# A change to a kernel

A Trainium2 kernel in raw Bass. Each change is traced through the code before it is run; then its result is given, and at the end why.

## The inputs

From the reference program:

~~~python
D_MODEL = 1024
BATCH = 1
SEQ = 256
DEPTH = 4
N_MIXERS = 3
HEAD_DIM = 64
RMS_EPS = 1e-6
NSA_HEADS = 16
NSA_GROUPS = 4
NSA_REP = NSA_HEADS // NSA_GROUPS
NSA_KV = NSA_GROUPS * HEAD_DIM
CMP_BLOCK = 32
CMP_STRIDE = 16
CMP_HIDDEN = 256
SLC_BLOCK = 64
SLC_TOPK = 16
WINDOW = 512
WIN_QBLOCK = 128
NSA_Q_CHUNK = 64
NSA_IN = NSA_HEADS * HEAD_DIM + 6 * NSA_KV + 3 * NSA_HEADS
NSA_SPLITS = [NSA_HEADS * HEAD_DIM + i * NSA_KV for i in range(7)]
MOBA_HEADS = 16
MOBA_BLOCK = 256
MOBA_TOPK = 3
MOBA_Q_CHUNK = 32
CONV_WIDTH = 3
D_FF = -(-8 * D_MODEL // (3 * 256)) * 256
DEPTH_2 = 2
MEM_LEN = 256
N_MIXERS_2 = 2
N_LAYERS_A = (DEPTH_2 + 1) // 2
N_LAYERS_B = DEPTH_2 // 2
MEM_HEADS = 4
MEM_HEAD_DIM = 128
MEM_W = MEM_HEADS * MEM_HEAD_DIM
CHUNK = 128
A_WIDTH = D_MODEL
A_GROUPS = 8
A_GROUP_DIM = A_WIDTH // A_GROUPS
MLA_HEADS = 8
Q_LORA = 512
KV_LORA = 256
NOPE_DIM = 128
ROPE_DIM = 64
V_DIM = 128
QK_DIM = NOPE_DIM + ROPE_DIM
ROPE_BASE = 10000.0
Q_BLOCK = 128
def setup_inputs(seed=0):
    out = dict(first_inputs(seed))
    for name, value in second_inputs(seed + 1).items():
        if name != "x":
            out[name + "_2"] = value
    return out
def setup_inputs(seed=0):
    import zlib
    import numpy as np
    out = dict(_drawn_inputs(seed))
    spreads = {}
    factors = {'mem_norm_g_2': 3.344,
     'mem_qn_g_2': 4.887,
     'mem_kn_g_2': 3.466,
     'a_ln_b_2': 2.711,
     'b_q_norm_g_2': 3.79,
     'b_qn_g_2': 3.256,
     'b_kn_g_2': 5.362,
     'moe_b_group_2': 3.065,
     'moe_b_expert_2': 3.12}
    for name, (base, spread) in spreads.items():
        noise = np.random.default_rng([zlib.crc32(name.encode()), seed]).standard_normal(out[name].shape)
        drawn = base * np.exp(spread * noise) if base else spread * noise
        out[name] = __import__('jax').numpy.asarray(drawn.astype(out[name].dtype))
    for name, factor in factors.items():
        out[name] = (out[name] * factor).astype(out[name].dtype)
    return out
~~~

## The kernel

This version passes the check below. Parts that the changes do not touch are left out, as marked.

~~~python
import math
from contextlib import ExitStack
import concourse.bass as bass
import numpy as np
from concourse import mybir
from concourse.alu_op_type import AluOpType as ALU
F32 = mybir.dt.float32
F32R = mybir.dt.float32r
BF16 = mybir.dt.bfloat16
I32 = mybir.dt.int32
ACT = mybir.ActivationFunctionType
AX = mybir.AxisListType.X
P = 128
T = 2
S = T * P
D = 1024
KD = D // P
PIECE = 2048
# ... lines 19 to 21 left out
SLOTS = 512
# ... lines 23 to 32 left out
N_EXPERT = N_GROUP * PER_GROUP
WHOLE = 4
PER_TILE = (N_EXPERT - WHOLE) // 4
# ... lines 36 to 39 left out
class Tally:
    def __init__(self):
        self.piece = 0
        self.fill = 0
# ... lines 44 to 49 stand in the diff
        self.chunk_free = []
        self.norm = 0
# ... lines 52 to 66 left out
    def chunk_read(self, gelu):
        self.chunk += 1
        self.act_z += 2 if gelu else 1
        self.dve_z += 0 if gelu else 1
        self.chunk_free.append((self.act_z, self.dve_z))
def build(nc, a, out):
    ctx = ExitStack()
    with ctx:
# ... lines 75 to 78 left out
        bank = [ctx.enter_context(nc.psum_tensor(f"bank{i}", [P, 512], F32)) for i in range(8)]
# ... lines 80 to 88 left out
        xh = sb("xh", [P, 12, S], F32R)
        xl = sb("xl", [P, 12, S], F32R)
        at_qT = -(-nc.sbuf_base // 32) * 32
        qT = sb("qT", [P, 8, S])
        at_kT = -(-nc.sbuf_base // 32) * 32
        kT = sb("kT", [P, 16, S])
# ... lines 95 to 130 left out
        half = sb("half", [P, 32])
# ... lines 132 to 191 left out
        cg = sb("cg", [P, SLOTS // P, PER_TILE + 1])
# ... lines 193 to 223 left out
        act_z_read = sem("act_z_read")
        dve_z_read = sem("dve_z_read")
        fill_ready = sem("fill_ready")
        act_fill_read = sem("act_fill_read")
        dve_fill_read = sem("dve_fill_read")
# ... lines 229 to 295 left out
        conv_acc = sem("conv_acc")
# ... lines 297 to 324 left out
        picked = sem("picked")
        slots_gathered = sem("slots_gathered")
        slot_heads = sem("slot_heads")
        slot_tails = sem("slot_tails")
# ... lines 329 to 331 left out
        slot_weights = sem("slot_weights")
        slot_weights_copied = sem("slot_weights_copied")
# ... lines 334 to 345 left out
        def walk(e):
# ... lines 347 to 352 left out
            for i in range(4):
# ... lines 354 to 356 left out
                zdst = lambda t, c, w: z[:, t, c:c + w]
# ... lines 358 to 360 left out
                if i % 3 == 0:
# ... lines 362 to 380 left out
                    e["gemm_out"](a["nsa_w_out"][j], KD)
                elif i == 1:
                    e["gemm_in"](a["moba_w_in"][0], 0, KD, [(512 * c, 512) for c in range(4)], zdst)
                    e["moba_flips"](0)
                    e["gemm_in"](a["moba_w_in"][0], 0, KD, [(2048, 512)], zdst)
                    e["moba_flips"](1)
                    e["moba"](a["moba_w_in"][0], (2560, 512), zdst)
                    e["prep"](o_src, KD, None, "o")
# ... lines 389 to 400 stand in the diff
                         if not isinstance(u, int) else
# ... lines 402 to 493 left out
        def scale_pair(q):
            at, n, _ = q["scale"]
            return rsh[:, at:at + 8].rearrange("p (t n) -> p t n", t=T)[:, :, n]
        def scale_of(q, t):
            at, n, _ = q["scale"]
# ... lines 499 to 504 left out
        def heads_of_64(branch):
            jobs = []
            for n in range(16):
# ... lines 508 to 511 left out
                for t in range(T):
# ... lines 513 to 520 left out
                    jobs.append(dict(scale=None, terms=[(queries[:, t * P:(t + 1) * P], keys)], nk=nk, extra=extra, diag=t, head=n,
                                     v=vals, col=HD * side_of, dv=HD, out=o[:, t, n * HD:(n + 1) * HD],
                                     first=branch != 2,
# ... lines 524 to 534 left out
        def flips_of_pairs(src, col, dst, n, first=0):
# ... lines 536 to 554 left out
        def flips_conv():
            return ([(s, d, m, 1.0) for s, d, m in flips_of_pairs(z, 0, qT, 8)],
                    [(s, d, m, 1.0) for s, d, m in flips_of_pairs(z, D, kT, 8)])
# ... lines 558 to 572 left out
        width_of = []
# ... lines 574 to 579 left out
        def plan_in(w, k0, K, chunks, dst, gelu=False, back=1, defer=False, between=None, pick=None):
            kp = min(K, 4)
            width_of.extend(kp * width for _, width in chunks for _ in range(0, K, kp))
        def add_positions(engine, kind, j, between=lambda ins: None):
            for s in range(2):
# ... lines 585 to 592 left out
                if s == 0:
                    between(ins)
            return ins
        nothing = lambda *x, **y: None
# ... lines 597 to 603 stand in the diff
        raw_slot.extend(n % RING for n in range(len(raw_slot), len(width_of)))
        raw_turn = [raw_slot[:n + 1].count(raw_slot[n]) for n in range(len(raw_slot))]
# ... lines 606 to 609 left out
        def _(sp):
# ... lines 611 to 615 left out
            def gemm_in(w, k0, K, chunks, dst, gelu=False, back=1, defer=False, between=None, pick=None):
                kp = min(K, 4)
                m = kp // 2
                for c0, width in chunks:
                    for k in range(0, K, kp):
# ... lines 621 to 623 left out
                            src = pick(w)[:, k:k + kp]
                        else:
# ... lines 626 to 632 stand in the diff
                         [w[(k + i) * P:(k + i + 1) * P, :] for i in range(2)])
                    c.piece += 1
                c.h += 4
            def glu(units, up, down):
                def gate_up_piece(u, k0, slot):
                    to = raw[:, slot, :].rearrange("p (k g n) -> p k g n", k=4, g=2)
                    for w in range(2):
                        sp.dma_start(to[:, :, w, :], up(u, w, k0).rearrange("(k p) n -> p k n", p=P))\
                            .then_inc(piece_loaded[slot], 16)
# ... lines 642 to 704 left out
            def moe(i):
                expert = {0: 0}
                def gate_up_piece(n, half):
                    to = raw_at(c.piece).rearrange("p (w k n) -> p w k n", w=2, k=4)
                    rows = "(k p) n -> p k n" if n < WHOLE else "(p k) n -> p k n"
                    load(c.piece, [to[:, w, :, :] for w in range(2)],
                         [a[name][i, expert[n]].rearrange(rows, k=KD)[:, 4 * half:4 * half + 4, :]
                          for name in ("moe_w_gate_2", "moe_w_up_2")])
                    c.piece += 1
# ... lines 714 to 730 left out
            walk(plan | dict(setup=setup, prep=prep, gemm_in=gemm_in, gemm_out=gemm_out, glu=glu, nsa_compress=nsa_compress,
                             moba=lambda w, chunk, dst: gemm_in(w, 0, KD, [chunk], dst), final_norm=final_norm, moe=moe))
# ... lines 733 to 736 left out
        def _(pe):
# ... lines 738 to 757 left out
            def prep(src, K, gain, source, first=0):
# ... lines 759 to 762 left out
                elif source == "z":
                    pe.wait_ge(act_z_read, c.act_z)
                    pe.wait_ge(dve_z_read, c.dve_z)
# ... lines 766 to 777 left out
            def three(y, x0, x1, cols, start, stop):
                nc.tensor.matmul(y, x0, cols(head), start=start, stop=False)
                nc.tensor.matmul(y, x0, cols(tail), start=False, stop=False)
                return nc.tensor.matmul(y, x1, cols(head), start=False, stop=stop)
            def chunk_bank_free():
                if c.chunk >= 2:
                    act_n, dve_n = c.chunk_free[c.chunk - 2]
                    pe.wait_ge(act_z_read, act_n)
                    pe.wait_ge(dve_z_read, dve_n)
            def chunk_piece(k0, K, k, width):
# ... lines 788 to 791 left out
                for kk in range(kp):
                    x = k0 + k + kk
                    if x % 2 == 0:
                        pe.wait_ge(split_tail, c.split_base + x // 2 + 1)
# ... lines 796 to 803 left out
            def gemm_in(w, k0, K, chunks, dst, gelu=False, back=1, defer=False, between=None, pick=None):
                for c0, width in chunks:
                    chunk_bank_free()
                    for k in range(0, K, min(K, 4)):
                        chunk_piece(k0, K, k, width)
# ... lines 809 to 832 stand in the diff
                v0 = c.unit
                def gate_up_piece(k0, slot, first=4):
                    for kk in range(4):
                        for t in range(T):
                            ins = three(bank[first + t][:, :], xh[:, k0 + kk, t * P:(t + 1) * P],
                                        xl[:, k0 + kk, t * P:(t + 1) * P],
                                        lambda r: r[:, slot, kk * 512:(kk + 1) * 512], k0 + kk == 0, k0 + kk == KD - 1)
                    ins.then_inc(piece_used, 1)
# ... lines 841 to 847 left out
                def down_piece(slot, first, final):
                    order = [(j, t, hf) for j in range(2) for t in range(T) for hf in range(2)]
                    if final:
                        order = [(j, t, hf) for hf in range(2) for t in range(T) for j in range(2)]
# ... lines 852 to 864 left out
                for i in range(2):
                    pe.wait_ge(split_tail, c.split_base + 2 * i + 2)
# ... lines 867 to 894 left out
            def flips(todo):
                for blocks, dst, m, scale in todo:
                    four(blocks, m, c.flip_reader(act_fill_read, dve_fill_read)[1])
            def flips_copied():
                pe.wait_ge(act_fill_read, c.act_f)
                pe.wait_ge(dve_fill_read, c.dve_f)
# ... lines 901 to 961 left out
            def nsa_queries(j):
                act_n, dve_n = c.chunk_free[c.chunk - 2]
# ... lines 964 to 966 left out
                pe.wait_ge(act_z_read, c.act_z)
                pe.wait_ge(dve_z_read, c.dve_z)
# ... lines 969 to 989 left out
            def nsa(j):
                act_n, dve_n = c.chunk_free[c.chunk - 2]
                pe.wait_ge(act_z_read, act_n)
                pe.wait_ge(dve_z_read, dve_n)
                pe.wait_ge(cmp_kv_copied, j + 1)
                def chunks_read():
                    pe.wait_ge(act_z_read, c.act_z)
                    pe.wait_ge(dve_z_read, c.dve_z)
# ... lines 998 to 1025 left out
            def moba_flips(f):
                act_n, dve_n = c.chunk_free[c.chunk - 2]
                pe.wait_ge(act_z_read, act_n)
                pe.wait_ge(dve_z_read, dve_n)
                flips(flips_moba()[f])
            def moba(w, chunk, dst):
                pe.wait_ge(act_z_read, c.act_z)
                pe.wait_ge(dve_z_read, c.dve_z)
                def values_piece(k):
                    return lambda: chunk_piece(0, KD, k, chunk[1])
                def values_in():
                    c.chunk_read(False)
                    pe.wait_ge(act_z_read, c.act_z)
                    pe.wait_ge(dve_z_read, c.dve_z)
                attend("moba", heads_of_64(None), {1: values_piece(0), 2: values_piece(4), 8: values_in})
            def conv_product(half):
                pass
# ... lines 1043 to 1058 stand in the diff
            def gmlp_values():
                pass
            def gmlp_queries():
                pe.wait_ge(act_z_read, c.act_z)
                pe.wait_ge(dve_z_read, c.dve_z)
                flips(flips_memq(2048, None))
# ... lines 1065 to 1073 left out
            def gmlp():
                act_n, dve_n = c.chunk_free[c.chunk - 2]
                pe.wait_ge(act_z_read, act_n)
                pe.wait_ge(dve_z_read, dve_n)
                def chunks_read():
                    pe.wait_ge(act_z_read, c.act_z)
                    pe.wait_ge(dve_z_read, c.dve_z)
# ... lines 1081 to 1087 left out
            def mla_queries(f):
                if f:
                    pe.wait_ge(keys_scaled, f)
                    if f == 2:
                        act_n, dve_n = c.chunk_free[c.chunk - 2]
                        pe.wait_ge(act_z_read, act_n)
                        pe.wait_ge(dve_z_read, dve_n)
                    flips(flips_mla()[f - 1])
            def mla_flips(f):
                if f == 0:
                    act_n, dve_n = c.chunk_free[c.chunk - 2]
                    pe.wait_ge(act_z_read, act_n)
                    pe.wait_ge(dve_z_read, dve_n)
# ... lines 1101 to 1104 left out
            def mla():
                pe.wait_ge(act_z_read, c.act_z)
                pe.wait_ge(dve_z_read, c.dve_z)
                attend("mla", heads_of_mla() + scores_of_memory(7))
            def moe(i):
                v0, c0 = c.unit, c.piece
                y0 = 8 * i
                def logits():
                    pe.wait_ge(router_split, 1)
                    for k in range(KD):
                        pe.wait_ge(split_tail, c.split_base + k // 2 + 1)
# ... lines 1116 to 1146 left out
                    nc.tensor.matmul(bank[7][:, 352:384], turn_rows, unit_hot, start=True, stop=True).then_inc(bases_spread, 1)
                def gather(k):
# ... lines 1149 to 1154 stand in the diff
                    ins.then_inc(slots_gathered, 1)
                def turn_pick():
# ... lines 1157 to 1160 left out
                            ins = nc.tensor.transpose(bank[2 + s // 2][:, at:at + P], pick[:, t, s * P:(s + 1) * P].bitcast(F32),
                                                      ident[:, :])
# ... lines 1163 to 1169 stand in the diff
                            nc.tensor.matmul(bank[7][:, n * s:n * s + n], pick[:, t, s * P:(s + 1) * P].bitcast(F32),
                                             cw[:, 0, t, :], start=(t == 0), stop=False)
                            ins = nc.tensor.matmul(bank[7][:, n * s:n * s + n], pick_two[t][:, s * P:(s + 1) * P].bitcast(F32),
                                                   cw[:, 1, t, :], start=False, stop=(t == T - 1))
                    ins.then_inc(slot_weights, 1)
                def gate_up_piece(n, half, beside={}):
                    pe.wait_ge(tail_made, c.piece + 1)
                    r = c.piece % RING
                    for kk in range(4):
                        k = 4 * half + kk
                        if n == WHOLE:
                            pe.wait_ge(slot_tails, KD * i + k + 1)
                        for s in tiles_of(n):
                            x0, x1 = (xh, xl) if n < WHOLE else (slot_xh, slot_xl)
                            ins = three(bank[gate_up_bank(n) + spot(n, s)][:, :].rearrange("p (w n) -> p w n", w=2),
                                        x0[:, k, s * P:(s + 1) * P], x1[:, k, s * P:(s + 1) * P],
                                        lambda x: x[:, r, :].rearrange("p (w k n) -> p k w n", w=2, k=4)[:, kk],
                                        k == 0, k == KD - 1)
                        if kk == 3:
                            ins.then_inc(piece_used, 1)
                        if kk in beside:
                            beside[kk]()
                    c.piece += 1
                def flip(n):
                    if n < WHOLE:
# ... lines 1195 to 1197 left out
                                ins = nc.tensor.transpose(bank[6][:, j * S + t * P:j * S + (t + 1) * P],
                                                          actb[:, t, j * P:(j + 1) * P], ident[:, :])
# ... lines 1200 to 1207 stand in the diff
                                                      ident[:, :])
                        ins.then_inc(gatedT, 1)
                def down_piece(n, beside=None):
                    pe.wait_ge(gated_tail, 2 * v0 + jobs_before(n + 1))
                    pe.wait_ge(tail_made, c.piece + 1)
                    if n == WHOLE:
# ... lines 1214 to 1240 left out
                def scatter():
# ... lines 1242 to 1249 left out
                    for hf in range(2):
                        pe.wait_ge(y_tail, y0 + 7 + hf)
# ... lines 1252 to 1262 left out
                for n in range(1, N_EXPERT):
                    if n > 1:
                        pe.wait_ge(gated, 2 * v0 + jobs_before(n if n <= WHOLE else n - 1))
                    gate_up_piece(n, 0, {1: lambda: gather(3)} if n == 3 else {})
                    if n > 1:
# ... lines 1268 to 1276 stand in the diff
                        down_piece(n - 1, (lambda: gather(4 * (n - 2) + 2)) if n in (2, 3) else None)
                    if n == 3:
                        gather(7)
# ... lines 1280 to 1288 left out
            walk(dict(setup=setup, late_setup=late_setup, prep=prep, stats=stats, gemm_in=gemm_in, gemm_out=gemm_out, glu=glu,
# ... lines 1290 to 1292 left out
                      conv=conv, final_norm=final_norm,
# ... lines 1294 to 1297 left out
        def _(act):
            c = Tally()
            def make_head(n, width):
                act.wait_ge(piece_loaded[raw_slot[n]], 32 * raw_turn[n])
                wait(act, piece_used, n - RING + 1)
                nc.scalar.activation(head[:, n % RING, 0:width], raw_at(n)[:, 0:width], ACT.Copy).then_inc(head_made, 1)
# ... lines 1304 to 1312 left out
            def load_table(func):
                nc.scalar.activation(table[:, c.tables:c.tables + 1], half[:, 0:1], func)
                c.tables += 1
            def setup():
# ... lines 1317 to 1323 left out
                nc.scalar.activation(gT[:, 0:EARLY], bank[0][:, 0:EARLY], ACT.Copy).then_inc(gains_ready, 1)
                act.wait_ge(gains_ready, 1)
            def late_setup():
                act.wait_ge(gains_banked, 2)
                nc.scalar.activation(gT[:, EARLY:124], bank[7][:, EARLY:124], ACT.Copy)
                nc.scalar.activation(rT[:, 0:88], bank[7][:, 128:216], ACT.Copy).then_inc(gains_ready, 1)
                act.wait_ge(small_loaded, 16 * 13)
                nc.scalar.activation(wrh, wr[:, :, :, :], ACT.Copy).then_inc(router_heads, 1)
# ... lines 1332 to 1364 left out
            def chunk_out(norm, chunk, dst, gelu):
# ... lines 1366 to 1369 left out
                for t in range(T if gelu else 1):
                    r = T * norm + t
                    y = dst(t, c0, width)
                    nc.scalar.activation(y, as_dst(bank[pair + t][:, 0:width], y), ACT.Gelu if gelu else ACT.Copy, scale=rstd[:, r:r + 1]).then_inc(act_z_read, 1)
                c.chunk_read(gelu)
            def gemm_in(w, k0, K, chunks, dst, gelu=False, back=1, defer=False, between=None, pick=None):
                kp = min(K, 4)
                for c0, width in chunks:
                    for k in range(0, K, kp):
# ... lines 1379 to 1381 left out
                        else:
                            step()
# ... lines 1384 to 1392 stand in the diff
            def glu(units, up, down):
                v0 = c.unit
                r = T * (c.norm - 1)
                def silu(u, first=4):
                    for t in range(T):
                        nc.scalar.activation(sil[:, t, :], bank[first + t][:, 0:FF], ACT.Silu,
                                             scale=rstd[:, r + t:r + t + 1]).then_inc(silu_done, 1)
                def gated_heads(v):
                    for t in range(T):
                        act.wait_ge(gatedT, 2 * v + (t + 1))
                        nc.scalar.activation(ah[:, :, t * P:(t + 1) * P],
                                             bank[6 + t][:, 0:2 * P].rearrange("p (j s) -> p j s", j=2),
                                             ACT.Copy).then_inc(gated_head, 1)
                def head_of(u, m):
                    act.wait_ge(piece_loaded[m % RING], 32 * u + 32 * (m // RING + 1))
                    act.wait_ge(piece_used, 3 * u + (m - RING + 1))
                    nc.scalar.activation(head[:, m % RING, :], raw[:, m % RING, :], ACT.Copy).then_inc(head_made, 1)
# ... lines 1410 to 1432 left out
            def flips(todo):
                for blocks, dst, m, scale in todo:
                    who, _ = c.flip_reader(act_fill_read, dve_fill_read)
                    if who == "act":
                        act.wait_ge(fill_ready, c.fill + 1)
                        b = bank[4 + c.at][0:m, :]
                        for y, k in copies_of(dst, scale):
                            ins = nc.scalar.activation(y, b.rearrange("p (k s) -> p k s", s=y.shape[-1]), ACT.Copy, scale=k)
                        ins.then_inc(act_fill_read, 1)
                    c.fill += 1
                    c.at = (c.at + 1) % 4
            def attend(part, jobs, beside={}):
                units = units_of(jobs)
                for i in range(len(units) + 3):
# ... lines 1447 to 1461 left out
                    if 2 <= i < len(units) + 2:
# ... lines 1463 to 1465 left out
                        nc.scalar.activation(probsT_of(u)[:, 0:w], bank[4 + u % 2][:, 0:w], ACT.Copy).then_inc(probT_copied, 1)
# ... lines 1467 to 1510 left out
            def nsa(j):
                act.wait_ge(act_z_read, c.act_z)
                act.wait_ge(dve_z_read, c.dve_z)
# ... lines 1514 to 1528 left out
            def moba_flips(f):
# ... lines 1530 to 1532 left out
                if f == 0:
                    load_table(ACT.Exp)
            def moba(w, chunk, dst):
                def values_out():
                    chunk_out(c.norm - 1, chunk, dst, False)
                attend("moba", heads_of_64(None), {1: step, 2: step, 3: values_out})
            def conv_product(half):
# ... lines 1540 to 1552 stand in the diff
                pass
            def gmlp_queries():
                act.wait_ge(act_z_read, c.act_z)
                act.wait_ge(dve_z_read, c.dve_z)
                flips(flips_memq(2048, qkg[:, 0:1]))
# ... lines 1558 to 1573 left out
            def mla_key_squares(f):
                act.wait_ge(act_z_read, c.act_z)
                act.wait_ge(dve_z_read, c.dve_z)
# ... lines 1577 to 1584 left out
            def mla_queries(f):
                if f:
                    flips(flips_mla()[f - 1])
                act.wait_ge(act_z_read, c.act_z)
                act.wait_ge(dve_z_read, c.dve_z)
# ... lines 1590 to 1613 left out
            def moe(i):
# ... lines 1615 to 1627 left out
                def gated_heads(n):
# ... lines 1629 to 1632 left out
                    else:
                        b = spot(n, 0)
                        nc.scalar.activation(ah[:, :, b * P:(b + 1) * P],
                                             bank[6 + b][:, 0:2 * P].rearrange("p (j s) -> p j s", j=2),
                                             ACT.Copy).then_inc(gated_head, 1)
                def y_heads(s):
                    last = last_of(s)
                    act.wait_ge(piece_used, c0 + 3 * last + 5 if last < N_EXPERT - 1 else c0 + 3 * N_EXPERT)
                    for hf in range(2):
                        nc.scalar.activation(rows_of(row_h, xh, s)[:, hf * 512:(hf + 1) * 512],
                                             bank[2 * (s % 2) + hf][:, :], ACT.Copy).then_inc(y_head, 1)
                act.wait_ge(router_sums, i + 1)
                nc.scalar.activation(lgT[0:72, :], bank[0][0:72, 0:S], ACT.Copy).then_inc(router_copied, 1)
                make_head(c0 + 2, PIECE)
                act.wait_ge(router_shifted, 2 * i + 1)
                nc.scalar.activation(rt[:, 1, :, 0:4], rt[:, 0, :, 0:4], ACT.Exp).then_inc(router_exp, 1)
                for t in range(T):
                    nc.scalar.activation(row_h[:, t, :, :], h[:, t, :].rearrange("q (p k) -> q k p", k=KD), ACT.Copy)\
# ... lines 1651 to 1656 stand in the diff
                make_head(c0 + 3, PIECE)
                make_head(c0 + 4, PIECE)
# ... lines 1659 to 1664 stand in the diff
                        slot_head(3)
                    elif n == last_of(0) - 1:
                        act.wait_ge(pick_turned, i + 1)
                        for s in range(2):
                            ins = nc.scalar.activation(pickT[:, 2 * s:2 * s + 2, :],
                                                       bank[2 + s][:, :].rearrange("p (s n) -> p s n", s=2), ACT.Copy)
                        ins.then_inc(pick_copied, 1)
                    elif n - 2 >= WHOLE and tile_of(n - 2) < tile_of(n - 1):
                        y_heads(tile_of(n - 2))
# ... lines 1674 to 1687 stand in the diff
                    if n in (2, 3):
                        slot_head(4 * (n - 2) + 2)
# ... lines 1690 to 1697 left out
            walk(dict(setup=setup, late_setup=late_setup, prep=prep, stats=stats, gemm_in=gemm_in, gemm_out=gemm_out, glu=glu,
# ... lines 1699 to 1701 left out
                      conv=conv, final_norm=final_norm,
# ... lines 1703 to 1706 left out
        def _(dve):
# ... lines 1708 to 1762 left out
            def prep(src, K, gain, source, first=0):
                if not first:
                    c.at = 0
                for f in range(first // 2 % 6, first // 2 % 6 + K // 2):
                    b = bank[4 + c.at]
                    dve.wait_ge(split_head, c.split + 1)
# ... lines 1769 to 1790 left out
            def chunk_out(norm, chunk, dst):
# ... lines 1792 to 1796 left out
                nc.vector.tensor_scalar(y, as_dst(bank[2 * (c.chunk % 2) + 1][:, 0:width], y), rstd[:, r:r + 1], None, ALU.mult).then_inc(dve_z_read, 1)
                c.chunk_read(False)
            def gemm_in(w, k0, K, chunks, dst, gelu=False, back=1, defer=False, between=None, pick=None):
# ... lines 1800 to 1813 left out
            def add_residual():
                for hf in range(2):
                    for t in range(T):
                        if 2 * hf + t < 3:
                            c.outputs += 1
                            dve.wait_ge(output_ready, c.outputs)
                        else:
                            dve.wait_ge(piece_used, c.piece)
# ... lines 1822 to 1830 stand in the diff
                r = T * (c.norm - 1)
                def gate_unit(u, first=4):
                    for t in range(T):
                        k = rstd[:, r + t:r + t + 1]
                        dve.wait_ge(silu_done, 2 * u + (2 * v0 + t + 1))
                        nc.vector.scalar_tensor_tensor(actb[:, t, :], bank[first + t][:, FF:2 * FF], k, sil[:, t, :],
# ... lines 1837 to 1869 left out
            def flips(todo):
                for blocks, dst, m, scale in todo:
                    who, _ = c.flip_reader(act_fill_read, dve_fill_read)
                    if who == "dve":
                        dve.wait_ge(fill_ready, c.fill + 1)
                        b = bank[4 + c.at][0:m, :]
                        for y, k in copies_of(dst, scale):
                            ins = nc.vector.tensor_scalar(y, b.rearrange("p (k s) -> p k s", s=y.shape[-1]), k, None, ALU.mult)
                        ins.then_inc(dve_fill_read, 1)
                    c.fill += 1
                    c.at = (c.at + 1) % 4
# ... lines 1881 to 2026 left out
            def moba(w, chunk, dst):
# ... lines 2028 to 2030 left out
            def conv_product(half):
                dve.wait_ge(act_z_read, c.act_z)
                dve.wait_ge(dve_z_read, c.dve_z)
                x, u = (z[:, :, at + 512 * half:at + 512 * half + 512] for at in (D, 2 * D))
                nc.vector.tensor_tensor(x, x, u, ALU.mult).then_inc(conv_in, 1)
            def conv_taps(half):
                flips(flips_conv()[1][2 * half:2 * half + 2])
                dve.wait_ge(act_fill_read, c.act_f)
                dve.wait_ge(dve_fill_read, c.dve_f)
                four = range(4 * half, 4 * half + 4)
                w = lambda i, k: rT[:, R_CONV + 8 * i + k:R_CONV + 8 * i + k + 1]
                for k in four:
                    ins = nc.vector.tensor_scalar(kT[:, 8 + k, :], kT[:, k, :], w(2, k), None, ALU.mult)
                link(ins)
                for i in (1, 2):
                    for k in four:
# ... lines 2047 to 2063 stand in the diff
                dve.wait_ge(rstd_ready, c.norm)
                dve.wait_ge(wide_loaded, 48)
# ... lines 2066 to 2070 left out
            def gmlp_norms():
                flips(flips_mixing())
                dve.wait_ge(act_z_read, c.act_z)
# ... lines 2074 to 2099 left out
            def gmlp_mixing():
                dve.wait_ge(act_z_read, c.act_z)
                dve.wait_ge(mixed, 1)
                mix(range(0, 4))
            def gmlp():
                def mix_rest():
                    dve.wait_ge(act_z_read, c.act_z)
# ... lines 2107 to 2395 left out
            walk(dict(setup=setup, late_setup=late_setup, prep=prep, stats=stats, gemm_in=gemm_in, gemm_out=gemm_out, glu=glu,
# ... lines 2397 to 2399 left out
                      conv=conv, final_norm=final_norm,
# ... lines 2401 to 2404 left out
        def _(pool):
# ... lines 2406 to 2495 left out
            def stats(src, width):
                n = T * c.norm
                pool.wait_ge(variance, c.norm + 1)
                nc.gpsimd.tensor_tensor(rstd[:, n:n + T], var[:, n:n + T], half[:, 0:T], ALU.pow).then_inc(rstd_ready, 1)
                c.norm += 1
            def head_rms(n):
                c.heads += 1
                pool.wait_ge(head_var, c.heads)
                nc.gpsimd.tensor_tensor(rsh[:, 0:T * n], varh[:, 0:T * n], half[:, 0:T * n], ALU.pow).then_inc(head_rstd, 1)
            def count_flips(n):
                for _ in range(n):
                    c.flip_reader(act_fill_read, dve_fill_read)
# ... lines 2508 to 2511 left out
            def gemm_in(w, k0, K, chunks, dst, gelu=False, back=1, defer=False, between=None, pick=None):
# ... lines 2513 to 2516 left out
            def double(j, chunk, kinds):
                act_n, dve_n = c.chunk_free[chunk]
                pool.wait_ge(act_z_read, act_n)
                pool.wait_ge(dve_z_read, dve_n)
# ... lines 2521 to 2526 left out
            def nsa_blocks(j):
# ... lines 2528 to 2530 left out
                pool.wait_ge(dve_fill_read, c.dve_f)
# ... lines 2532 to 2536 left out
            def gmlp_norms():
                count_flips(2)
                pool.wait_ge(act_fill_read, c.act_f)
                pool.wait_ge(dve_fill_read, c.dve_f)
# ... lines 2541 to 2543 left out
                nc.gpsimd.tensor_tensor(lnr[:, :], lnr[:, :], half[:, 0:T], ALU.pow).then_inc(ln_rstd, 1)
# ... lines 2545 to 2547 left out
            def mla():
                for at, n in ((24, 4), (32, 4), (8, 4), (16, 4), (0, MEM_H)):
                    c.heads += 1
                    pool.wait_ge(head_var, c.heads)
                    nc.gpsimd.tensor_tensor(rsh[:, at:at + T * n], varh[:, at:at + T * n], half[:, 0:T * n], ALU.pow)\
                        .then_inc(head_rstd, 1)
            def moe(i):
                pool.wait_ge(h_ready, c.h)
# ... lines 2556 to 2569 stand in the diff
    from concourse.bass_utils import run_bass_kernel_spmd as _run
    nc = _bacc.Bacc("TRN2", target_bir_lowering=False, num_devices=1)
# ... lines 2572 to 2580 left out
~~~

## The check

Each version is built for the chip and then run in the instruction-level simulator with its race detector on. The run must end, and the outputs must be finite and agree with the reference within bounds. A version can fail by a data race, a semaphore race, a deadlock, NaN or inf, wrong values, a read of memory that it has not written, or a refusal by the build. The simulator fills memory that was never written with NaN and refuses most reads of bytes that still belong to an earlier tile.

## Change 1, to the kernel above

~~~diff
--- before.py
+++ after.py
@@ -44,6 +44,7 @@
         self.at = 0
         self.readers = [[]] * 4
         self.split = 0
+        self.out_base = 0
         self.split_base = 0
         self.turn = self.act_f = self.dve_f = 0
         self.chunk = self.act_z = self.dve_z = 0
@@ -389,12 +390,11 @@
                     e["gemm_out"](a["moba_w_out"][0], KD)
                 else:
                     for cols, then, half in (((1024, 2048), "conv_product", 0), ((1536,), "conv_taps", 0),
-                                             ((2560,), "conv_product", 1), ((0,), "conv_taps", 1), ((512,), None, 0)):
+                                             ((2560,), "conv_product", 1), ((0,), "conv_taps", 1)):
                         e["gemm_in"](a["conv_w_in"][0], 0, KD, [(c, 512) for c in cols], zdst)
-                        if then:
-                            e[then](half)
-                    e["conv"]()
-                    e["gemm_out"](a["conv_w_out"][0], KD)
+                        e[then](half)
+                    e["gemm_in"](a["conv_w_in"][0], 0, KD, [(512, 512)], zdst, between=lambda: e["conv"](0))
+                    e["gemm_out"](a["conv_w_out"][0], KD, first=8, between=lambda: e["conv"](1))
                 e["prep"](h_src, KD, G_FFN + 8 * i, "h")
                 e["stats"](lambda t: h[:, t, :], D)
                 e["glu"](11, lambda u, w, k0: a[("ffn_w_gate", "ffn_w_up")[w]][i, k0 * P:(k0 + 4) * P, bass.ds(u * FF, FF)]
@@ -597,7 +597,7 @@
         plan = dict.fromkeys(("setup", "late_setup", "prep", "stats", "norm_memory_keys", "memory_keys", "nsa_blocks",
                               "nsa_split", "nsa_compress", "nsa_gelu", "nsa_queries", "nsa_hidden", "nsa_keys_values", "nsa", "moba_flips", "conv_product", "conv_taps", "conv", "final_norm", "gmlp_norms", "gmlp_queries",
                               "gmlp_values", "gmlp_mixing", "gmlp", "mla_key_rope", "mla_key_squares", "mla_queries", "mla_flips", "mla"), nothing)
-        walk(plan | dict(gemm_in=plan_in, gemm_out=lambda w, K: width_of.extend([PIECE] * (K // 2)),
+        walk(plan | dict(gemm_in=plan_in, gemm_out=lambda w, K, **_: width_of.extend([PIECE] * (K // 2)),
                          glu=lambda units, *x: width_of.extend([PIECE] * (3 * units)),
                          nsa_compress=lambda j: width_of.extend([PIECE] * 4), moe=plan_moe,
                          moba=lambda w, chunk, dst: plan_in(w, 0, KD, [chunk], dst)))
@@ -626,7 +626,7 @@
                             src = w.rearrange("(k p) n -> p k n", p=P)[:, k:k + kp, c0:c0 + width]
                         load(c.piece, [slot[:, 0:m], slot[:, m:kp]], [src[:, 0:m], src[:, m:kp]])
                         c.piece += 1
-            def gemm_out(w, K):
+            def gemm_out(w, K, first=0, between=None):
                 for k in range(0, K, 2):
                     slot = raw_at(c.piece).rearrange("p (k n) -> p k n", k=2)
                     load(c.piece, [slot[:, i, :] for i in range(2)],
@@ -809,24 +809,36 @@
                         if between and not k:
                             between()
                     c.chunk_read(gelu)
-            def gemm_out(w, K):
+            def gemm_out(w, K, first=0, between=None):
+                if between:
+                    c.split_base = c.out_base
                 for k in range(0, K, 2):
                     pe.wait_ge(split_tail, c.split_base + k // 2 + 1)
                     pe.wait_ge(tail_made, c.piece + 1)
                     s = c.piece % RING
                     final = k == K - 2
                     order = [(kk, t, hf) for kk in range(2) for t in range(T) for hf in range(2)]
+                    late = None
                     if final:
                         order = [(kk, t, hf) for hf in range(2) for t in range(T) for kk in range(2)]
+                    elif between and not k:
+                        late = (c.chunk - 1) % 2
+                        order = [(kk, t, hf) for t in (1 - late, late) for kk in range(2) for hf in range(2)]
                     for i, (kk, t, hf) in enumerate(order):
-                        ins = three(bank[2 * t + hf][:, :], xh[:, k + kk, t * P:(t + 1) * P],
-                                    xl[:, k + kk, t * P:(t + 1) * P],
+                        if t == late and i == 4:
+                            pe.wait_ge(act_z_read, c.act_z)
+                            pe.wait_ge(dve_z_read, c.dve_z)
+                        x = (first + k + kk) % 12
+                        ins = three(bank[2 * t + hf][:, :], xh[:, x, t * P:(t + 1) * P],
+                                    xl[:, x, t * P:(t + 1) * P],
                                     lambda r: r[:, s, kk * 1024 + hf * 512:kk * 1024 + hf * 512 + 512],
                                     k + kk == 0, k + kk == K - 1)
                         if final and kk == 1 and i < 7:
                             ins.then_inc(output_ready, 1)
                     ins.then_inc(piece_used, 1)
                     c.piece += 1
+                    if between and not k:
+                        between()
                 c.h += 4
                 c.halves = True
             def glu(units, up, down):
@@ -1043,16 +1055,17 @@
             def conv_taps(half):
                 pe.wait_ge(conv_in, half + 1)
                 flips(flips_conv()[1][2 * half:2 * half + 2])
-            def conv():
-                act_n, dve_n = c.chunk_free[c.chunk - 2]
-                pe.wait_ge(act_z_read, act_n)
-                pe.wait_ge(dve_z_read, dve_n)
-                flips(flips_conv()[0][0:2])
-                pe.wait_ge(act_z_read, c.act_z)
-                pe.wait_ge(dve_z_read, c.dve_z)
-                flips(flips_conv()[0][2:4])
-                c.split_base = c.split
-                c.split += 4
+            def conv(half):
+                if half:
+                    pe.wait_ge(act_z_read, c.act_z)
+                    pe.wait_ge(dve_z_read, c.dve_z)
+                else:
+                    act_n, dve_n = c.chunk_free[c.chunk - 1]
+                    pe.wait_ge(act_z_read, act_n)
+                    pe.wait_ge(dve_z_read, dve_n)
+                    c.out_base = c.split
+                flips(flips_conv()[0][2 * half:2 * half + 2])
+                c.split += 2
             def gmlp_norms():
                 pe.wait_ge(ws_loaded, 16)
                 flips(flips_mixing())
@@ -1149,6 +1162,7 @@
                     pe.wait_ge(picked, i + 1)
                     pe.wait_ge(row_tails, T * (i + 1))
                     wait(pe, slot_tails, KD * i + k)
+                    pe.wait_ge(slot_weights_copied, i + 1)
                     for t in range(T):
                         nc.tensor.matmul(bank[7][:, :], row_h[:, t, k, :], pick[:, t, :], start=(t == 0), stop=False)
                         ins = nc.tensor.matmul(bank[7][:, :], row_l[:, t, k, :], pick[:, t, :], start=False, stop=(t == T - 1))
@@ -1163,7 +1177,7 @@
                     ins.then_inc(pick_turned, 1)
                 def weights_of_slots():
                     pe.wait_ge(weights_ready, i + 1)
-                    pe.wait_ge(slot_tails, KD * (i + 1))
+                    pe.wait_ge(picked, i + 1)
                     n = PER_TILE + 1
                     for s in range(4):
                         for t in range(T):
@@ -1200,8 +1214,6 @@
                         ins.then_inc(gatedT, 2)
                     else:
                         b = spot(n, 0)
-                        if n == WHOLE + 1:
-                            pe.wait_ge(slot_weights_copied, i + 1)
                         pe.wait_ge(gated, 2 * v0 + jobs_before(n) + 1)
                         for j in range(2):
                             ins = nc.tensor.transpose(bank[6 + b][:, j * P:(j + 1) * P], actb[:, b, j * P:(j + 1) * P],
@@ -1268,9 +1280,9 @@
                         flip(n - 1)
                     if n in (2, 3):
                         gather(4 * (n - 2))
-                    elif n == WHOLE:
+                    gate_up_piece(n, 1, {1: lambda: gather(4 * (n - 2) + 1)} if n in (2, 3) else {})
+                    if n == 1:
                         weights_of_slots()
-                    gate_up_piece(n, 1, {1: lambda: gather(4 * (n - 2) + 1)} if n in (2, 3) else {})
                     if n == last_of(0) - 2:
                         turn_pick()
                     if n > 1:
@@ -1384,9 +1396,11 @@
                         if between and not k:
                             between()
                     chunk_out(c.norm - back, (c0, width), dst, gelu)
-            def gemm_out(w, K):
+            def gemm_out(w, K, first=0, between=None):
                 for k in range(0, K, 2):
                     step()
+                    if between and not k:
+                        between()
                 c.h += 4
             def final_norm():
                 c.h += 2
@@ -1540,13 +1554,14 @@
                 pass
             def conv_taps(half):
                 flips(flips_conv()[1][2 * half:2 * half + 2])
-            def conv():
-                flips(flips_conv()[0])
-                for f in range(4):
+            def conv(half):
+                flips(flips_conv()[0][2 * half:2 * half + 2])
+                for f in range(2 * half, 2 * half + 2):
                     act.wait_ge(conv_acc, f + 1)
-                    nc.scalar.activation(xh[:, 2 * f:2 * f + 2, :], kT[:, 8 + 2 * f:10 + 2 * f, :], ACT.Copy)\
+                    x = (2 * f + 8) % 12
+                    nc.scalar.activation(xh[:, x:x + 2, :], kT[:, 8 + 2 * f:10 + 2 * f, :], ACT.Copy)\
                         .then_inc(split_head, 1)
-                c.split += 4
+                    c.split += 1
             def gmlp_norms():
                 flips(flips_mixing())
             def gmlp_values():
@@ -1651,6 +1666,7 @@
                         .then_inc(row_heads, 1)
                 act.wait_ge(router_shifted, 2 * i + 2)
                 nc.scalar.activation(r1[:, 5, :], r1[:, 4, :], ACT.Exp).then_inc(router_exp, 1)
+                load_table(ACT.Silu)
                 act.wait_ge(rstd_ready, c.norm)
                 silu(0)
                 gated_heads(0)
@@ -1659,6 +1675,9 @@
                 make_head(c0 + 5, PIECE)
                 make_head(c0 + 6, PIECE)
                 silu(1)
+                act.wait_ge(slot_weights, i + 1)
+                nc.scalar.activation(cg[:, :, :], bank[7][:, 0:4 * (PER_TILE + 1)].rearrange("p (s n) -> p s n", s=4), ACT.Copy)\
+                    .then_inc(slot_weights_copied, 1)
                 for n in range(2, N_EXPERT):
                     make_head(c0 + 3 * n + 1, PIECE)
                     if n == 3:
@@ -1674,14 +1693,11 @@
                     gated_heads(n - 1)
                     if n in (2, 3):
                         slot_head(4 * (n - 2))
-                    elif n == WHOLE:
-                        act.wait_ge(slot_weights, i + 1)
-                        nc.scalar.activation(cg[:, :, :], bank[7][:, 0:4 * (PER_TILE + 1)].rearrange("p (s n) -> p s n", s=4), ACT.Copy)\
-                            .then_inc(slot_weights_copied, 1)
-                        act.wait_ge(slot_weights_copied, i + 1)
                     make_head(c0 + 3 * n + 2, PIECE)
                     if n in (2, 3):
                         slot_head(4 * (n - 2) + 1)
+                    elif n == WHOLE:
+                        act.wait_ge(slot_weights_copied, i + 1)
                     silu(n)
                     if c0 + 3 * n + 3 < len(width_of):
                         make_head(c0 + 3 * n + 3, width_of[c0 + 3 * n + 3])
@@ -1822,9 +1838,11 @@
                         x = h[:, t, hf * 512:(hf + 1) * 512]
                         nc.vector.tensor_tensor(x, x, bank[2 * t + hf][:, :], ALU.add).then_inc(h_ready, 1)
                 c.h += 4
-            def gemm_out(w, K):
+            def gemm_out(w, K, first=0, between=None):
                 for k in range(0, K, 2):
                     step()
+                    if between and not k:
+                        between()
                 add_residual()
             def glu(units, up, down):
                 v0 = c.unit
@@ -2047,17 +2065,18 @@
                         y = kT[:, 8 + k, i:S]
                         ins = nc.vector.scalar_tensor_tensor(y, kT[:, k, 0:S - i], w(2 - i, k), y, ALU.mult, ALU.add)
                     link(ins)
-            def conv():
-                flips(flips_conv()[0])
+            def conv(half):
+                flips(flips_conv()[0][2 * half:2 * half + 2])
                 dve.wait_ge(act_fill_read, c.act_f)
                 dve.wait_ge(dve_fill_read, c.dve_f)
-                for f in range(4):
+                for f in range(2 * half, 2 * half + 2):
                     y = kT[:, 8 + 2 * f:10 + 2 * f, :]
                     nc.vector.tensor_tensor(y, y, qT[:, 2 * f:2 * f + 2, :], ALU.mult).then_inc(conv_acc, 1)
-                for f in range(4):
+                for f in range(2 * half, 2 * half + 2):
                     y = kT[:, 8 + 2 * f:10 + 2 * f, :]
+                    x = (2 * f + 8) % 12
                     dve.wait_ge(split_head, c.split + 1)
-                    nc.vector.tensor_tensor(xl[:, 2 * f:2 * f + 2, :], y, xh[:, 2 * f:2 * f + 2, :].bitcast(F32),
+                    nc.vector.tensor_tensor(xl[:, x:x + 2, :], y, xh[:, x:x + 2, :].bitcast(F32),
                                             ALU.subtract).then_inc(split_tail, 1)
                     c.split += 1
             def final_norm():
@@ -2556,14 +2575,16 @@
                 nc.gpsimd.iota(slot_of, pattern=[[1, SLOTS]], base=0, channel_multiplier=0,
                                allow_small_or_imprecise_dtypes=True).then_inc(slots_numbered, 1)
                 c.h += 4
-            def residual(*x):
+            def residual(*x, first=0, between=None):
+                if between:
+                    between()
                 c.h += 4
             def final_norm():
                 c.h += 2
             walk(plan | dict(setup=setup, stats=stats, gemm_in=gemm_in, gemm_out=residual, glu=residual, final_norm=final_norm, moe=moe,
                              norm_memory_keys=norm_memory_keys, memory_keys=memory_keys, nsa_blocks=nsa_blocks, nsa_queries=lambda j: count_flips(5),
                              nsa_hidden=nsa_hidden, moba_flips=lambda f: count_flips((6, 2)[f]),
-                             moba=lambda w, chunk, dst: c.chunk_read(False), conv_taps=lambda half: count_flips(2), conv=lambda: count_flips(4),
+                             moba=lambda w, chunk, dst: c.chunk_read(False), conv_taps=lambda half: count_flips(2), conv=lambda half: count_flips(2),
                              gmlp_norms=gmlp_norms, gmlp_queries=gmlp_queries, mla=mla))
 def kernel(**inputs):
     import concourse.bacc as _bacc
~~~

### Trace

1. The hunks in order.
- `Tally`: adds `out_base`, a host-side count.
- `walk`: the column-512 chunk carries `conv(0)` as its `between`, and `gemm_out` gets `first=8` and `conv(1)`.
- Plan and SP: signatures only; piece widths are unchanged.
- PE `gemm_out`: split base, xh/xl index `(first+k+kk)%12`, order of the first piece over banks 0-3, waits on `act_z_read` and `dve_z_read`, then `between`.
- PE `conv(half)`: two flips per call through banks 4-7.
- PE moe: `gather` waits on `slot_weights_copied`; `weights_of_slots` (bank 7) moves from n==4 to n==1 and swaps its `slot_tails` wait for `picked`; `flip` loses one wait.
- ACT: `between` in `gemm_out`, halved `conv`, a Silu table load, and the `cg` copy moved to just after `silu(1)`.
- DVE: `between`, halved `conv`.
- Pool: `residual` calls `between`; `conv` counts two flips.

2. Slots of the split operand. `x = (2 * f + 8) % 12` gives f=0→8, f=1→10, f=2→0, f=3→2. PE with first=8 reads k=0→8,9; k=2→10,11; k=4→0,1; k=6→2,3. Weight rows follow k, so pair f meets weight rows 2f and 2f+1. ACT writes xh and DVE writes xl at the same x, each as [P,2,S] within the 12 slots.

3. Does conv(0) overwrite an input of the running chunk? That chunk reads `k0 + k + kk`, which is 0..7, and conv(0) writes 8..11. PE's earlier reads of 8..11 are ahead of the new flips in PE program order. Matmuls complete in order, and the writer gets there through `fill_ready`, the fill-read waits and `conv_acc`. Closed.

4. Does conv(1) overwrite xh 0..3 before the column-512 chunk is done with them? PE issues all of that chunk, then conv(1) waits for `c.act_z` and `c.dve_z`, then transposes. DVE waits for both fill counts before `conv_acc` reaches 3, and ACT writes xh[0:2] only after `act.wait_ge(conv_acc, f + 1)` with f=2. The first gemm_out piece reads 8,9, and the second 10,11, neither of which conv(1) writes. DVE writes xl after `split_head`, later still. Closed.

5. Split counts. Let PE's split count at conv(0) be B. `c.out_base = c.split` stores B, and the remaining in-piece (k=4) still waits on the old `split_base`. conv(0) makes B+2 and conv(1) B+4. gemm_out waits for B+1, B+2, B+3, B+4 at k=0,2,4,6. ACT and DVE add one per f, also four in all. `conv_acc` is met as 1,2 and then 3,4. The one conv mixer is i=2 of `range(4)`, so the absolute counts hold.

6. Right data for the flips. `flips_conv()[0][0:2]` covers four 128-column blocks, z columns 0..511. conv(0) runs before PE's `c.chunk_read` for the new chunk, so `chunk_free[c.chunk - 1]` is the column-0 chunk. Pairs 2:4 cover 512..1023 and wait for all chunks. Taps of both halves were issued earlier in DVE's program. The products wait on both fill semaphores, so qT is present. `conv_taps` ends in `link(ins)`, whose body is left out; the old conv also relied on it.

7. Banks in gemm_out. Chunk number q uses banks 2*(q%2) and the next, as DVE's `bank[2 * (c.chunk % 2) + 1]` shows. After the last chunk `late = (c.chunk - 1) % 2` names its pair. For late=0 the order is t=1 at i=0..3 and t=0 at i=4..7; for late=1 it is reversed. The 1-late pair was the column-0 chunk, and conv(0) waited for its readers. At i=4 PE waits for the last readers. Per bank, kk=0 with `start` precedes kk=1. Flips in between touch banks 4-7 only, so they clear no `has_written` bits in banks 0-3. The last piece keeps its `output_ready` pattern of three signals. Closed.

8. Can the conv interleaving hang? At gemm_out k=0, ACT and DVE take `step()`, then conv(1). PE needs the tail from that step or an earlier one, the split tails from conv(0), and the last `chunk_out`, all earlier in both programs. PE then fills; each reader copies; DVE multiplies; ACT writes heads; DVE writes tails. No link points forward. In gemm_in, PE and ACT show `if between and not k`. DVE's and Pool's bodies are left out, so their call of `between` cannot be confirmed. Pool's `residual` calls it once, matching two flips.

9. Bank 7 at n==1. Does `weights_of_slots` hit live contents? The bases at columns 320:352 feed slot numbering, and `picked` is the wait placed before it. Flips of n<4 use `bank[6]` alone. The first `gather` is at n==2, and PE now waits `slot_weights_copied >= i+1` there, which ACT raises on the copy that reads bank 7. So PE write → ACT read → gather write is ordered. That the pick buffers and the bases' read precede `picked` rests on DVE code left out. Groups in bank 7 run to completion one s at a time; the Trainium skill says first_mm clears bits and not data, so earlier columns survive.

10. Does dropping the `slot_tails` wait expose bank 7 to the late flips? gather(7) is at n==3. `gate_up_piece(4, 1)` waits `KD * i + k + 1` up to 8i+8, before flip(4) and flip(5) at n=5 and 6. All reads of gather output precede reuse. The removed wait in `flip` protected the old `cg` copy, and every gather now waits for that copy. Closed.

11. Can the moe move deadlock? ACT now stops after `silu(1)` for `slot_weights`. PE reaches it after the two gate/up pieces of expert 1; ACT has already made heads through c0+6 and run silu(1). PE then needs `picked` and `weights_ready`. Both stages are in the left-out DVE lines. A cycle would need DVE to raise one of them only after head c0+7, silu(2) or a similar later action of ACT or PE. ACT's shown router work, both `router_exp` increments and the row heads, is before silu(0), so the ACT inputs shown are available. No printed line closes the cycle.

12. `cg` and the table. The copy gives [P,4,PER_TILE+1] from 4*(PER_TILE+1) columns, as before. ACT keeps its own `slot_weights_copied` wait at n==4, ahead of silu(4). For i=1, the readers of the previous `cg` belong to the earlier moe, whose results feed this one's h. `load_table(ACT.Silu)` writes one more `table` column per moe from `half`, two in all if moe runs in both layers; the width of `table` is left out. It is an ordinary activation on written input.

13. Weighing. The riskiest new access is conv(1)'s write of xh[0:4] just after the last input chunk. PE's waits before the flips, together with `conv_acc`, close it. The bank 7 reuse is closed by the new wait in `gather`. What remains are unseen places, among them DVE's position of `weights_ready`, `between` in two gemm_in bodies, and the table width. The printed lines show no fault, so the forecast is a pass, with a hang as the chief residual risk.

Verdict before the run: it passes the check (chance of passing: 80 in 100).

### Result

The version passed the check. It also gave the right result on a Trainium2 chip.

## Why change 1 passed

A near version failed with a data race:

~~~text
RaceCondition: Single-core race (core 0)
READ(qT) without proper synchronization with prior op WRITE(qT) which is DVE instruction #695, but this READ is only synchronized with DVE instructions through #693.
Prior Instruction I-16516 : DVE TensorScalarPtr wait:S[fill_ready]>=56 out=[dt.float32@qT_set:[[2048, 128], [1, 512]]] in=[dt.float32@bank4_set:[[512, 128], [1, 512]], 1] op0=AluOpType.mult reverse0=False op1=AluOpType.bypass reverse1=False apply_transpose=False is_tensor_scalar_addr=False is_scalar_tensor_tensor=False is_tensor_tensor_scan=False negate_second_output=False  update:S[dve_fill_read]++1
[cut]
~~~

From that version to this one:

~~~diff
--- before.py
+++ after.py
@@ -2069,4 +2069,5 @@
                 flips(flips_conv()[0][2 * half:2 * half + 2])
                 dve.wait_ge(act_fill_read, c.act_f)
+                dve.wait_ge(dve_fill_read, c.dve_f)
                 for f in range(2 * half, 2 * half + 2):
                     y = kT[:, 8 + 2 * f:10 + 2 * f, :]
~~~

The change holds because every engine reaches the split conv in the same order and each reuse has a wait. The place most easily broken is DVE's product in `conv(half)`. `nc.vector.tensor_tensor(y, y, qT[:, 2 * f:2 * f + 2, :], ALU.mult)` reads qT right after `flips(flips_conv()[0][2 * half:2 * half + 2])`, and DVE itself may have written part of that qT range in those flips.

The line that keeps it right is `dve.wait_ge(dve_fill_read, c.dve_f)`. The near version lacks only that line. Its message names a DVE write of qT from bank4, 512 elements per partition, `update:S[dve_fill_read]++1`, as instruction #695, while the later read of qT is synchronized only through #693. The reader is likely the product; the message as printed does not name it. The remaining `dve.wait_ge(act_fill_read, c.act_f)` covers only the ACT copies.

The rule comes from the message, and the Trainium skill's VectorE page agrees: the DRAIN does not make a same-engine read-after-write safe, so a wait or an explicit drain is needed.

Elsewhere, `gather` now waits for `slot_weights_copied` before it overwrites bank 7. PE's first output piece waits for `act_z_read` and `dve_z_read` at `i == 4`, before it touches the last chunk's banks.

The trace in hindsight. The forecast was right. Steps 4 and 6 bear on it: step 4 has "DVE waits for both fill counts before `conv_acc` reaches 3", and step 6 has "The products wait on both fill semaphores"; the near version isolates that same wait. The trace never said that the hazard is DVE against its own write, and named conv(1)'s write of xh as the riskiest access instead.

Steps 6, 8, 9, 11 and 12 rested partly on left-out lines: `link`, the `between` call in DVE's and Pool's `gemm_in`, the reads before `picked`, the place of `weights_ready`, and the width of `table`. The pass settles these for the simulated run, and the chip gave the right result.

To carry over. When a VectorE block is split into halves that each copy PSUM into a buffer and then read it, check that each half waits on VectorE's own copy count as well as ScalarE's, since program order on VectorE does not make the read safe.
